# A change to a kernel

A Trainium2 kernel in raw Bass. Each change is traced through the code before it is run; then its result is given, and at the end why.

## The inputs

From the reference program:

~~~python
D_MODEL = 2048
BATCH = 1
SEQ = 256
DEPTH = 2
CHUNK = 64
MIX_A = D_MODEL
MIX_B = D_MODEL
MIX = MIX_A + MIX_B
H_A = 8
DV_A = MIX_A // H_A
DK_A = DV_A // 2
QK_A = H_A * DK_A
H_B = 8
DB = MIX_B // H_B
CONV_W = 4
LRU_C = 8.0
EPS = 1e-6
SEG_SIZES = [2 * QK_A, MIX_A, MIX_A, MIX_A, H_A, H_A, MIX_B, MIX_B]
SPLIT_AT = [int(s) for s in np.cumsum(SEG_SIZES)[:-1]]
N_IN = int(sum(SEG_SIZES))
DEPTH_2 = 4
N_MIXERS = 3
HEAD_DIM = 128
MIX_WIDTH = (3 * D_MODEL) // 4
MIX_HEADS = MIX_WIDTH // HEAD_DIM
MEM_WIDTH = D_MODEL // 4
MEM_HEADS = MEM_WIDTH // HEAD_DIM
BRANCH_WIDTH = MIX_WIDTH + MEM_WIDTH
N_MEM = 256
GMLP_GROUP = 128
Q_BLOCK = 128
DIFF_HEAD_DIM = HEAD_DIM // 2
REL_BUCKETS = 32
REL_MAX_DIST = 128
NEG = -1e30
A_IN = 2 * MIX_WIDTH + MEM_WIDTH + BRANCH_WIDTH
B_IN = 3 * MIX_WIDTH + MIX_HEADS + MEM_WIDTH + BRANCH_WIDTH
C_IN = 3 * MIX_WIDTH + MEM_WIDTH + BRANCH_WIDTH
N_A = (DEPTH_2 + 2) // 3
N_B = (DEPTH_2 + 1) // 3
N_C = DEPTH_2 // 3
def setup_inputs(seed=0):
    out = dict(first_inputs(seed))
    for name, value in second_inputs(seed + 1).items():
        if name != "x":
            out[name + "_2"] = value
    return out
def setup_inputs(seed=0):
    import zlib
    import numpy as np
    out = dict(_drawn_inputs(seed))
    spreads = {}
    factors = {'i_bias': 8.0,
     'head_norm_g': 4.263,
     'b_a': 8.0,
     'b_x': 8.0,
     'mem_norm_g_2': 8.0,
     'mem_q_norm_g_2': 8.0,
     'mem_k_norm_g_2': 8.0,
     'a_ln_g_2': 5.253,
     'a_ln_b_2': 8.0,
     'b_q_norm_g_2': 8.0,
     'b_k_norm_g_2': 8.0,
     'c_q_norm_g_2': 8.0,
     'c_k_norm_g_2': 7.994,
     'c_subln_g_2': 8.0}
    for name, (base, spread) in spreads.items():
        noise = np.random.default_rng([zlib.crc32(name.encode()), seed]).standard_normal(out[name].shape)
        drawn = base * np.exp(spread * noise) if base else spread * noise
        out[name] = __import__('jax').numpy.asarray(drawn.astype(out[name].dtype))
    for name, factor in factors.items():
        out[name] = (out[name] * factor).astype(out[name].dtype)
    return out
~~~

## The kernel

This version passes the check below. Parts that the changes do not touch are left out, as marked.

~~~python
from contextlib import ExitStack
import concourse.bass as bass
import numpy as np
from concourse import mybir
F32 = mybir.dt.float32
F32R = mybir.dt.float32r
ALU = mybir.AluOpType
ACT = mybir.ActivationFunctionType
AX = mybir.AxisListType
P = 128
D = 2048
S = 256
KT = D // P
CH = 512
NB = 8
KB = KT // NB
RING = 4
LEAD = 3
FIRST = 2
MEM_AT = (0, 2, 4, 6)
TBC = 16
EPS = 1e-6
HA = 8
DV = 256
COL_QK, COL_V, COL_O, COL_ZA = 0, 2048, 4096, 6144
COL_G = 8192
COL_XB = 8208
COL_ZB = 10256
MIXW = 1536
MH = 12
NG, HG, QC, LB, LW, BA, BX, LM = 0, 16, 32, 96, 112, 176, 192, 208
NPAR = 224
NG2, FGN, MQ, MK_, BQ, BK, CQ, CK, CS = 0, 64, 80, 84, 88, 89, 90, 91, 92
NPAR2 = 93
C_ID, C_TRI, C_CAUSAL, C_BLK, C_BMUL, C_ONE = 0, 128, 384, 768, 1152, 1280
N_CONST = C_ONE + 1
def bucket_onehot():
    oh = np.zeros((32, 384), np.float32)
    first = BUCKET_FIRST
    for r in range(383):
        rel = r - 255
        n = abs(rel)
        b = n if n < 8 else 8 + sum(n >= f for f in first)
        oh[(16 if rel > 0 else 0) + b, r] = 1.0
    return oh
BUCKET_FIRST = (12, 16, 23, 32, 46, 64, 91)
# ... lines 47 to 54 left out
    for base, m in ((C_CAUSAL, causal), (C_BLK, block)):
# ... lines 56 to 68 left out
        self.src, self.ready, self.dst, self.kt0, self.gain, self.store = src, ready, dst, kt0, gain, store
        self.rs, self.sub, self.taps, self.bias, self.to = rs, sub, taps, bias, to
        self.two, self.cols, self.weights = two, cols, weights
        self.hn, self.g, self.xt, self.chunk, self.at, self.pt, self.ms = hn, g, xt, chunk, at, pt, ms
        self.mode, self.bank, self.gives = mode, bank, gives
        self.times = times
        self.form, self.par, self.emptied, self.order = form, par, emptied, order
BANKS = {
# ... lines 77 to 83 left out
EMPTIED = {"hn": "hn_out", "vt": "vt_out", "cq": "cq_x", "cx": "cx_x", "mv": "mv_out", "to": "to_out",
           "gt": "gt_out", "zb": "zb_out", "ge": "ge_x", "ox": "ox_out"}
TIMES = {"tp_pe": 2, "tp_hi": 2, "tp_lo": 2, "ge_o": 2, "ge_x": 2, "ge_y": 2, "ge_t": 2}
class Plan:
    def __init__(self):
        self.slots = []
        self.at = {}
        self.chunks = 0
        self.blocks = 0
        self.emptier = [None, None]
    def here(self):
        return len(self.slots)
    def piece(self, slot, kind, **kw):
        p = Piece(kind, **kw)
        self.at.setdefault(slot, []).append(p)
        return p
    def empty(self, n):
        self.slots += [None] * n
    def chunk(self, weights, form, src, kind, need=None, order=None, **kw):
        par = self.chunks % 2
        c = Piece("chunk", weights=weights, form=form, src=src, par=par, emptied=self.emptier[par],
                  order=order or range(NB))
        self.chunks += 1
        for i in range(NB):
            self.slots.append((c, i, self.blocks, (need or {}).get(i)))
            self.blocks += 1
        c.done = self.blocks
        e = self.piece(self.here(), kind, chunk=c, **kw)
        self.emptier[par] = (EMPTIED[kind], e)
        return e
    def pair(self, a, b, ends, need=None):
        cs = []
        for weights, form, src, kind, kw in (a, b):
# ... lines 117 to 135 left out
        count, last, holder, used = {}, {}, {}, {}
# ... lines 137 to 153 left out
def make_plan():
    pl = Plan()
    def tp(slot, src, ready, dst, kt0, gain):
        return pl.piece(slot, "tp", src=src, ready=ready, dst=dst, kt0=kt0, gain=gain)
    def tiles(pieces, signal="tp_lo", where=(0, 2, 4, 6)):
        if signal == "tp_lo":
            return {i + h: (signal, p, h) for i, p in zip(where, pieces) for h in range(2)}
        return {i: (signal, p) for i, p in zip(where, pieces)}
    def gate_rows(slot, two):
        pl.piece(slot, "gates_row", two=two)
        for r in range(2):
            pl.piece(slot + 1 + r, "gates_ser", two=two, r=r)
        pl.piece(slot + 3, "gates_sum", two=two)
        if two:
            pl.piece(slot + 4, "gates_exp")
# ... lines 169 to 196 left out
    for l in range(2):
        base = pl.here()
        pl.piece(base + 1, "rs", dst="x")
        pl.piece(base + 4, "rx")
        for j in range(4):
            pl.chunk(("w_in", l, COL_QK + CH * j, 0), "feat", "u", "cq", need=tiles(xt) if j == 0 else None)
            for r in range(2):
                pl.piece(pl.here() + 1 + r, "conv", to="cq", r=r, l=l, taps=QC + 4 * j)
            pl.piece(pl.here() + 3, "cqs", j=j)
        pl.piece(base + 33, "gates_w", cols=16, weights=("w_in", l, COL_G))
        g = pl.piece(base + 36, "gates_mm", xt=xt[3])
        pl.piece(base + 39, "gates_in", g=g, l=l, two=True)
        gate_rows(base + 40, True)
        pl.piece(base + 50, "gates_col", g=g)
        ya, lr = [], []
        for p in range(4):
            pl.chunk(("w_in", l, COL_V + CH * p, 0), "tok", "u", "mv")
            pl.chunk(("w_in", l, COL_O + CH * p, 0), "tok", "u", "to")
            pl.chunk(("w_in", l, COL_ZA + CH * p, 0), "tok", "u", "gt")
            s = pl.here()
            for hh in range(2):
                ms = pl.piece(s + 1 + 2 * hh, "ms", l=l, h=2 * p + hh)
                pl.piece(s + 2 + 2 * hh, "mo", ms=ms, l=l, h=2 * p + hh, hh=hh)
            mf = pl.piece(s + 5, "mf", l=l, p=p)
            ya.append(tp(s + 8, "o", ("mf_out", mf), "y", 4 * p, ("par", l * NPAR + HG + 4 * p, 1)))
        def lru_in(p):
# ... lines 223 to 235 left out
        def lru_gate(p):
            pl.chunk(("w_in", l, COL_ZB + CH * p, 0), "feat", "u", "zb")
            pl.piece(pl.here() + 4, "lrz", l=l, p=p)
            lr.append(pl.piece(pl.here() + 5, "lry", l=l, p=p))
        pl.piece(pl.here() + 5, "load_wax", l=l, p=0)
        lru_in(0)
        for j in range(4):
            pl.chunk(("w_out", l, CH * j, 0), "tok", "y", "ox", j=j, store=False,
                     need=tiles(ya) if j == 0 else None)
        for p in range(4):
# ... lines 246 to 266 left out
    for i in range(4):
# ... lines 268 to 271 left out
        base = pl.here()
        pl.piece(base + 1, "load_kv", i=i)
        need = tiles(xt)
        def gate(grp):
            pl.chunk(w_in + (col_g + CH * grp, 0), "tok", "u", "gt")
        def queries(col, sub, gain, dst, need=None):
            hn = pl.chunk(w_in + (col, 0), "tok", "u", "hn", need=need, rs="x", sub=sub)
            pl.piece(pl.here() + 3, "qt", hn=hn, gain=gain, dst=dst, store=None)
        def attention(mode, grp, slot):
            late = mode == "C"
            for j in range(4):
# ... lines 283 to 297 left out
        if kind == "A":
            pl.piece(base + 3, "wst_in", a=i // 3)
            pl.piece(base + 20, "wst", a=i // 3, r=0)
            pl.piece(base + 21, "wst", a=i // 3, r=1)
            for j in range(3):
                pl.chunk(w_in + (MIXW + CH * j, 0), "tok", "u", "ge", to=("vg", j), need=need)
                pl.piece(pl.here() + 1, "lst", a=i // 3, j=j)
                need = None
            pl.piece(base + 3 + 4 * (i == 0), "rs", dst="x", times="f" if i == 0 else None)
            for j in range(3):
                pl.piece(pl.here() + 2 + j, "ln", a=i // 3, j=j)
# ... lines 309 to 316 left out
                ts.append(tp(pl.here() + 4, "o", ("sv_out", sv), "y", 4 * grp, None))
        else:
            queries(col_mq, 4, ("par2", MQ + i, "mem"), "qt", need=need)
            pl.piece(base + 3, "rs", dst="x")
            gate(3)
            tm = attention("mem", 3, pl.here() - NB + 4)
            if kind == "B":
                pl.piece(base + 5, "rx")
                pl.piece(base + 6, "gates_w", cols=MH, weights=("b_w_in_2", 0, 3 * MIXW))
                g = pl.piece(base + 9, "gates_mm", xt=xt[3])
                pl.piece(base + 12, "gates_in", g=g, l=2, two=False)
                gate_rows(base + 13, False)
            ts = []
            sub, gq, gk = (4, BQ, BK) if kind == "B" else (8, CQ, CK)
            for grp in range(3):
                queries(CH * grp, sub, ("par2", gq, kind), "qt")
                queries(MIXW + CH * grp, sub, ("par2", gk), "kt")
                pl.chunk(w_in + (2 * MIXW + CH * grp, 0), "tok", "u", "vt", rs="x", store=None)
                h = pl.here()
                gate(grp)
                ts.append(attention(kind, grp, h - 3 if kind == "B" else h - 4))
        need = tiles([ts[0], ts[1], tm, ts[2]])
        order = [0, 1, 2, 3, 6, 7, 4, 5]
        xt = []
        oxs = pl.pair(*((("w_out_2", i, CH * j, 0), "tok", "y", "ox", dict(j=j, store=i == 3, order=order))
# ... lines 342 to 352 left out
def log1p_poly(x, s, s2, acc, step, parts=(0, 1, 2)):
    def run(v):
        if 0 in parts:
            step(v.tensor_scalar(s, x, 2.0, None, ALU.add))
            step(v.reciprocal(s, s))
            step(v.tensor_tensor(s, s, x, ALU.mult))
            step(v.tensor_tensor(s2, s, s, ALU.mult))
            step(v.tensor_scalar(acc, s2, 1.0 / 19, None, ALU.mult))
        for part, ks in ((1, (17, 15, 13, 11)), (2, (9, 7, 5, 3))):
            for k in ks if part in parts else ():
                step(v.scalar_tensor_tensor(out=acc, in0=acc, scalar=1.0 / k, in1=s2, op0=ALU.add, op1=ALU.mult))
        if 2 not in parts:
            return
        step(v.scalar_tensor_tensor(out=acc, in0=acc, scalar=1.0, in1=s, op0=ALU.add, op1=ALU.mult))
        step(v.tensor_scalar(acc, acc, 2.0, None, ALU.mult))
    return run
def program(nc, A, out):
    pl = make_plan()
    V, SC_E, T, G = nc.vector, nc.scalar, nc.tensor, nc.gpsimd
    with ExitStack() as ctx:
        def sb(name, shape, dt=F32):
            return ctx.enter_context(nc.sbuf_tensor(name, shape, dt))
        def bank(name, n):
            return ctx.enter_context(nc.psum_tensor(name, [P, n, 512], F32))
        sems = {}
        def sem(name):
            if name not in sems:
                sems[name] = ctx.enter_context(nc.semaphore(name))
            return sems[name]
        RAW = sb("weights_raw", [P, RING, KB, CH])
        WH = sb("weights_hi", [P, RING, KB, CH], F32R)
        WL = sb("weights_lo", [P, RING, KB, CH], F32R)
        ACTS = {"u": (sb("u_hi", [P, KT, S], F32R), sb("u_lo", [P, KT, S], F32R)),
                "y": (sb("y_hi", [P, KT, S], F32R), sb("y_lo", [P, KT, S], F32R))}
        X = sb("x_rows", [P, 2, D])
        CST = sb("constants_sb", [P, N_CONST])
        PAR = sb("params_one", [P, 2 * NPAR])
        PAR2 = sb("params_two", [P, NPAR2])
        PARQ = sb("query_gains", [P, NPAR2])
        SM = sb("smalls", [P, 256])
        QKB = sb("qk_tiles", [P, 4096])
        W = sb("work", [P, 13824])
        ACC = bank("acc", 4)
        TR = bank("tr", 2)
        SCB = bank("sc", 1)
        NMB = bank("nm", 1)
        kvd = nc.dram_tensor("kv_scratch", [4, 2, P, 1024], F32).ap()
        tbd = nc.dram_tensor("bias_scratch", [MH, TBC, 384], F32).ap()
        def view(t, at, *dims):
            n = int(np.prod(dims))
            v = t[:, at:at + n]
            if len(dims) == 2:
                v = v.rearrange("p (a b) -> p a b", b=dims[1])
            if len(dims) == 3:
                v = v.rearrange("p (a b c) -> p a b c", b=dims[1], c=dims[2])
            return v
        ID = CST[:, C_ID:C_ID + P]
        ONE = CST[:, C_ONE:C_ONE + 1].to_broadcast([P, P])
        TZ = view(W, 0, 2, 512)
        SZ = view(W, 1024, 2, 512)
        O = view(W, 2048, 2, 512)
        JK = view(W, 3072, 512)
        VB4 = view(W, 3584, 2, 2, 257)
        TO = view(W, 4612, 2, 512)
        E = view(W, 5636, 384)
        PTM = view(W, 6020, 384)
        XP = view(W, 6404, 4, 259)
        CV = view(W, 7440, 4, 256)
        ZB = view(W, 8464, 4, 256)
        TRB = view(W, 9488, 4, 256)
        TIB = view(W, 10512, 4, 256)
        SQB = view(W, 11536, 4, 256)
        ZT = view(W, 12560, 4, 256)
        ROWS_L = view(W, 10512, 7, 256)
        WGR_L = view(W, 8464, KT, 16)
        QT = view(W, 3584, 4, 256)
        KTB = view(W, 4608, 4, 256)
        VB = view(W, 5632, 2, 512)
        WGR_B = view(W, 5632, KT, 16)
        WGH = ACTS["y"][0][:, 0:8].rearrange("p k (a b) -> p (k a) b", b=P)
        WGL = ACTS["y"][1][:, 0:8].rearrange("p k (a b) -> p (k a) b", b=P)
        SQ = view(W, 6656, 2, 512)
        NBUF = view(W, 7680, 2, 512)
        LBM = [view(W, 8704, 384), view(W, 12560, 384)]
        PB = [view(W, 9216, 512), view(W, 9728, 512)]
        PTB = view(W, 10240, 512)
        BT = [view(W, 10752, 256), view(W, 11008, 256)]
        BM = [view(W, 11264, 384), view(W, 11776, 384)]
        ROWS_B = view(W, 11776, 7, 256)
        TBV = view(W, 12560, 384)
        TBL = view(W, 12160, MH)
        OH = view(W, 12944, 384)
        LNG = view(W, 3584, MIXW)
        LNB = view(W, 5120, MIXW)
        UG = view(W, 4608, 2, 512)
        WS = view(W, 7680, MH, P)
        GX = [view(W, 9728, 512), TZ[:, 0]]
        GT = [view(W, 3072, 512), TZ[:, 1]]
        VG = view(W, 10752, 2, MIXW)
        WAX = view(QKB, 2048, 2, 4, 256)
        FG = view(QKB, 0, D)
        MK = view(QKB, 2048, 4, 256)
        MV = view(QKB, 3072, 2, 512)
        WT = view(QKB, 0, MH, P)
        BSR = view(QKB, 1536, P)
        BST = view(QKB, 1664, MH)
        DG = view(W, 5636, 2, P)
        DG_B = view(W, 9216, 2, P)
        RB = sb("rms_rows", [P, S])
        MGT = sb("mem_gains", [P, 16])
        MGR = view(W, 640, P)
        DECAY = sb("lru_decay", [P, 2, 16])
        at = [0]
        def small(n):
            at[0] += n
            return SM[:, at[0] - n:at[0]]
        SSQ = small(8)
        MS = small(2)
        RSTD = {"x": small(2), "m": small(2), "f": small(2)}
        HALF = {"x": small(2), "m": small(2), "f": small(2)}
        SS = small(16)
        PWH = small(16)
        TW = small(16)
        DEN = small(4)
        R4 = small(4)
        R2 = small(4)
        ST_FLAT = small(36)
        ST = ST_FLAT[:, 0:24].rearrange("p (a b) -> p a b", b=6)
        MVS = small(8).rearrange("p (a b) -> p a b", b=2)
        VV = small(4)
        PW4 = small(4)
        SC4 = small(4)
        GC = small(32)
        NMX = small(4)
        SMX = small(4)
        RR = small(4)
        NLAM = small(1)
        LAMS = small(2)
        MH_ = small(16)
        GB = small(6)
        def wait(eng, name, p):
            if isinstance(p, Piece):
                p = (p.n + 1) * TIMES.get(name, 1)
            if p:
                eng.wait_ge(sem(name), p)
        def ref(eng, r):
            if r is not None and len(r) == 3:
                half(eng, r[0], r[1], r[2])
            elif r is not None:
                wait(eng, r[0], r[1])
        def half(eng, name, p, h):
            eng.wait_ge(sem(name), 2 * p.n + h + 1)
        block = ctx.enter_context(nc.Block())
        def gate_cols(w, raw, cols):
            if cols == MH:
                return w[:, :, 0:MH], raw[:, :, 0:MH]
            return (w[:, :, 0:64].rearrange("p k (g c) -> p k g c", c=32)[:, :, :, 0:HA],
                    raw.rearrange("p k (g c) -> p k g c", c=HA))
        def w_rows(weights, row0, rows, cols):
            name, l, col = weights
            return A[name][l][row0:row0 + rows, col:col + cols]
        def done(p):
            return p.chunk.done
        def param(gain, k):
            if gain[0] == "mg":
                return MGT[:, gain[1] + k:gain[1] + k + 1]
            if gain[0] == "par":
                return PAR[:, gain[1] + k:gain[1] + k + 1]
            c = gain[1] + (k if gain[2] == 1 else 0)
            return PAR2[:, c:c + 1]
        def acc(p):
            return ACC[:, 2 * p.chunk.par:2 * p.chunk.par + 2, :]
        @block.sync
        def _(sp):
            sp.dma_start(CST[:, C_ID:C_ID + P], A["consts"][:, C_ID:C_ID + P]).then_inc(sem("id_in"), 16)
            mem = A["mem_2"][0].rearrange("(t p) d -> p t d", p=P)
            for n in range(pl.here()):
                slot = pl.slots[n]
                if slot:
                    c, i, b, _ = slot
                    if b in MEM_AT:
                        j = MEM_AT.index(b)
                        cs = slice(CH * j, CH * j + CH)
                        sp.dma_start(X[:, :, cs], mem[:, :, cs]).then_inc(sem("x_in%d" % j), 16)
                    if b >= RING:
                        sp.wait_ge(sem("lo_done"), b - RING + 1)
                    name, l, col, row = c.weights
                    src = w_rows((name, l, col), row + c.order[i] * KB * P, KB * P, CH)
                    sp.dma_start(RAW[:, b % RING], src.rearrange("(t p) n -> p t n", p=P)).then_inc(
                        sem("loaded%d" % (b % RING)), 16)
        @block.gpsimd
        def _(pool):
            G.memset(MH_, -0.5).then_inc(sem("pool_const"), 1)
            pool.wait_ge(sem("x_in1"), 16)
            PR = view(W, 0, 5, P)
# ... lines 548 to 567 left out
            for c, name in ((0, "i_bias"), (2, "f_bias")):
                pool.dma_start(GB[0:HA, c:c + 2], A[name].rearrange("l h -> h l"),
                               allow_slow_non_contiguous=True).then_inc(sem("par_in"), 16)
            pool.dma_start(GB[0:MH, 4:5], A["b_b_f_2"].rearrange("l h -> h l"),
                           allow_slow_non_contiguous=True).then_inc(sem("par_in"), 16)
            LAMB = view(W, 1024, 256)
            pool.dma_start(LAMB, bass.AP(tensor=A["c_lam_2"].tensor, offset=0, ap=[[0, P], [1, 256]])
# ... lines 575 to 580 left out
            def bias_in(h):
                for a in range(P // TBC):
                    pool.dma_start(BT[h % 2][TBC * a:TBC * a + TBC],
                                   bass.AP(tensor=tbd.tensor, offset=h * TBC * 384 + P - 1 - TBC * a,
                                           ap=[[383, TBC], [1, 256]])).then_inc(sem("bt_in%d" % (h % 2)), 16)
            def power(src, dst, ready, p, gives, extra=None):
                wait(pool, ready, p)
                G.tensor_tensor(dst, src, MH_[:, 0:src.shape[1]], ALU.pow).then_inc(sem(gives), 1)
            for n in range(pl.here()):
                for p in pl.at[n]:
# ... lines 591 to 645 left out
                    elif k == "wst_in":
                        wait(pool, "ox_out", p.last.get("ox"))
                        pool.dma_start(WS, A["a_w_s_2"][p.a].rearrange("h t s -> t h s")).then_inc(sem("ws_in"), 16)
                        wait(pool, "fn_out", 4)
                        pool.dma_start(BSR[0:MH], A["a_b_s_2"][p.a]).then_inc(sem("ws_in"), 16)
                    elif k == "cb":
                        pool.wait_ge(sem("tb_st"), 16)
# ... lines 653 to 655 left out
                        if p.n + 1 < MH:
                            if p.n:
                                pool.wait_ge(sem("cb_out"), p.n)
                            bias_in(p.n + 1)
                        wait(pool, "lg_l", p.last.get("lg"))
                        pool.wait_ge(sem("bt_in%d" % (p.n % 2)), 16 * (P // TBC) * (p.n // 2 + 1))
                        b, bm = BT[p.n % 2], BM[p.n % 2]
                        G.tensor_tensor(bm[:, 0:128], b[:, 128:256], CST[:, C_BLK:C_BLK + 128], ALU.add)
                        G.tensor_tensor(bm[:, 128:384], b, CST[:, C_BLK + 128:C_BLK + 384], ALU.add).then_inc(sem("cb_out"), 1)
        def stored(p):
            n_ = 0
            for q in ("qt", "vt"):
                r = p.last.get(q)
                while r is not None:
                    n_ += bool(r.store)
                    r = r.last.get(q)
            return n_
        @block.scalar
        def _(act):
            def split(b):
                act.wait_ge(sem("loaded%d" % (b % RING)), 16 * (b // RING + 1))
                if b >= RING:
                    act.wait_ge(sem("mm_done"), b - RING + 1)
                SC_E.activation(WH[:, b % RING], RAW[:, b % RING], ACT.Copy).then_inc(sem("hi_done"), 1)
            steps = [0]
            def step(ins):
                steps[0] += 1
                ins.then_inc(sem("act_step"), 1)
                act.wait_ge(sem("act_step"), steps[0])
            def tanh(dst, src, **kw):
                return SC_E.activation(dst, src, ACT.Tanh, **kw)
            act.dma_start(MGR[0:16], A["mem_norm_g_2"].rearrange("(k p) -> k p", p=P)).then_inc(sem("mg_in"), 16)
            for n in range(pl.here()):
# ... lines 689 to 696 left out
                for p in pl.at[n]:
# ... lines 698 to 766 left out
                    elif k == "tbias":
                        act.wait_ge(sem("tb_pe"), 1)
                        SC_E.activation(TBV[0:MH], NMB[0:MH, 0, 0:384], ACT.Copy).then_inc(sem("tb_out"), 1)
                    elif k == "cqs":
                        wait(act, "cq_c", p)
# ... lines 772 to 779 left out
                    elif k == "gates_row":
                        R = ROWS_L if p.two else ROWS_B
                        h = HA if p.two else MH
                        wait(act, "gl_a", p)
                        SC_E.activation(R[0:h, 2], R[0:h, 2], ACT.Exp, scale=-1.0).then_inc(sem("gl_e"), 1)
                    elif k == "gates_exp":
                        wait(act, "gl_b", last["gates_sum"])
                        SC_E.activation(ROWS_L[0:HA, 4], ROWS_L[0:HA, 4], ACT.Exp, scale=-1.0).then_inc(sem("gl_x"), 1)
                    elif k == "mv":
                        act.wait_ge(sem("mm_done"), done(p))
# ... lines 790 to 809 left out
                    elif k == "ms":
                        wait(act, "ms_arg", p)
                        wait(act, "gc_out", last["gates_col"])
                        SC_E.activation(E[:, 0:256], E[:, 0:256], ACT.Exp, scale=-1.0, bias=GC[:, p.h:p.h + 1])
                        SC_E.activation(E[:, 256:384], E[:, 256:384], ACT.Exp, scale=-1.0,
                                        bias=GC[:, 8 + p.h:9 + p.h]).then_inc(sem("ms_exp"), 1)
                    elif k == "lgate":
                        wait(act, "lw_pe", p)
# ... lines 818 to 859 left out
                    elif k == "pt":
                        wait(act, "pt_pe", p)
                        wait(act, "pv_pe", last.get("pv"))
                        n_ = 512 if p.mode == "mem" else 384
                        SC_E.activation(PTB[:, 0:n_], TR[:, 0, 0:n_], ACT.Copy).then_inc(sem("pt_out"), 1)
                    elif k == "ge":
                        act.wait_ge(sem("mm_done"), done(p))
# ... lines 867 to 883 left out
        def _(dve):
            steps = [0]
            def step(ins):
                steps[0] += 1
                ins.then_inc(sem("dve_step"), 1)
                dve.wait_ge(sem("dve_step"), steps[0])
            def split(b):
                dve.wait_ge(sem("hi_done"), b + 1)
                V.tensor_tensor(WL[:, b % RING], RAW[:, b % RING], WH[:, b % RING].bitcast(F32),
                                ALU.subtract).then_inc(sem("lo_done"), 1)
            def stt(dst, a, scalar, b, op0, op1):
                return V.scalar_tensor_tensor(out=dst, in0=a, scalar=scalar, in1=b, op0=op0, op1=op1)
            for n in range(pl.here()):
# ... lines 897 to 904 left out
                for p in pl.at[n]:
# ... lines 906 to 910 left out
                    elif k == "params":
                        dve.wait_ge(sem("par_pe"), 1)
                        V.tensor_copy(PAR[:, 0:4 * 112], TR[:, 0, 0:4 * 112])
                        step(V.tensor_copy(PAR2[:], TR[:, 1, 0:NPAR2]))
                        V.tensor_copy(SM[:, 250:251], TR[:, 1, 0:1]).then_inc(sem("par_out"), 1)
                        PL = PAR[:].rearrange("p (l c) -> p l c", l=2)
                        LM2 = view(W, 1280, 2, 16)
# ... lines 918 to 920 left out
                        LAMB = view(W, 1024, 4, 64)
# ... lines 922 to 929 left out
                    elif k == "params_log":
                        PL = PAR[:].rearrange("p (l c) -> p l c", l=2)
# ... lines 932 to 1023 left out
                    elif k == "cqs":
                        wait(dve, "cq_t", p)
                        stt(view(QKB, 1024 * p.j, 4, 256), TRB, 1.0, CV, ALU.add, ALU.mult).then_inc(sem("cq_out"), 1)
                    elif k == "gates_w":
                        wait(dve, "wg_hi", p)
# ... lines 1029 to 1032 left out
                    elif k == "gates_in":
                        wait(dve, "gm_pe", p.g)
                        wait(dve, "rx_out", last["rx"])
                        R = ROWS_L if p.two else ROWS_B
                        h = HA if p.two else MH
                        f0 = 32 if p.two else 0
                        c = 2 + p.l
                        if p.two:
                            V.tensor_tensor(R[0:h, 0], NMB[0:h, 0, 0:256], RB[0:h], ALU.mult)
                        step(V.tensor_tensor(R[0:h, 1], NMB[f0:f0 + h, 0, 0:256], RB[f0:f0 + h], ALU.mult))
                        if p.two:
                            V.tensor_scalar(R[0:h, 0], R[0:h, 0], GB[0:h, p.l:p.l + 1], None, ALU.add)
                        V.tensor_scalar(R[0:h, 1], R[0:h, 1], GB[0:h, c:c + 1], None, ALU.add).then_inc(sem("gr_in"), 1)
                        wait(dve, "gr_in", p)
                        stt(R[0:h, 2], R[0:h, 1], -1.0, R[0:h, 1], ALU.mult, ALU.max).then_inc(sem("gl_a"), 1)
                    elif k == "gates_row":
                        R = ROWS_L if p.two else ROWS_B
                        h = HA if p.two else MH
                        r = [R[0:h, j] for j in range(7)]
                        V.memset(r[6], 0.0)
                        wait(dve, "gl_e", p)
                        log1p_poly(r[2], r[3], r[4], r[5], step, (0,))(V)
                    elif k == "gates_ser":
                        R = ROWS_L if p.two else ROWS_B
                        h = HA if p.two else MH
                        r = [R[0:h, j] for j in range(7)]
                        log1p_poly(r[2], r[3], r[4], r[5], step, (1 + p.r,))(V)
                    elif k == "gates_sum":
                        R = ROWS_L if p.two else ROWS_B
                        h = HA if p.two else MH
                        r = [R[0:h, j] for j in range(7)]
                        step(stt(r[1], r[1], 0.0, r[5], ALU.min, ALU.subtract))
                        step(V.tensor_tensor_scan(r[2], r[1], r[6], 0.0, ALU.add, ALU.add))
                        if p.two:
                            step(V.tensor_tensor(r[0], r[0], r[2], ALU.subtract))
                            step(V.tensor_tensor_scan(r[3], r[0], r[0], 0.0, ALU.max, ALU.max))
                            V.tensor_tensor(r[4], r[2], r[3], ALU.add).then_inc(sem("gl_b"), 1)
                        else:
                            V.tensor_scalar(r[3], r[2], -1.0, None, ALU.mult).then_inc(sem("gl_b"), 1)
                    elif k == "gates_col":
                        wait(dve, "gc_pe", p)
                        V.tensor_copy(GC, TR[:, 0, 0:32]).then_inc(sem("gc_out"), 1)
                    elif k == "gt":
                        wait(dve, "gt_t", p)
                        for t in range(2):
                            i = stt(SZ[:, t], TZ[:, t], 1.0, acc(p)[:, t], ALU.add, ALU.mult)
                        i.then_inc(sem("gt_out"), 1)
                    elif k == "ms":
                        wait(dve, "ms_pe", p)
                        V.tensor_tensor(E[:, 0:256], TR[:, 0, 0:256], CST[:, C_TRI:C_TRI + 256], ALU.add)
                        V.tensor_tensor(E[:, 256:384], TR[:, 0, 128:256], CST[:, C_TRI:C_TRI + 128], ALU.add).then_inc(sem("ms_arg"), 1)
                        wait(dve, "ms_exp", p)
                        wait(dve, "mo_pe", last.get("mo"))
                        stt(PTM, SCB[:, 0, 0:384], 0.25 * float(DV // 2) ** -0.5, E, ALU.mult, ALU.mult).then_inc(sem("ms_p"), 1)
                    elif k == "mo":
                        wait(dve, "mo_pe", p)
                        wait(dve, "to_out", last["to"])
                        if p.hh == 0:
                            wait(dve, "tp_pe", last.get("tp"))
                        for t, ps in enumerate((NMB, SCB)):
                            c = slice(256 * p.hh, 256 * p.hh + 256)
                            stt(O[:, t, c], TO[:, t, c], 1.0, ps[:, 0, 0:256], ALU.add, ALU.mult)
                            i = V.tensor_copy(DEN[:, 2 * t + p.hh:2 * t + p.hh + 1], ps[:, 0, 256:257])
                        i.then_inc(sem("mo_out"), 1)
                    elif k == "mf":
                        wait(dve, "mo_out", last["mo"])
                        wait(dve, "gc_out", last["gates_col"])
                        for q in range(4):
                            i = V.bn_stats(ST[:, q], O[:, q // 2, (q % 2) * 256:(q % 2) * 256 + 256])
                        step(i)
                        for q in range(4):
                            V.bn_aggr(MVS[:, q], ST[:, q])
                        step(stt(R4, DEN, -1.0, DEN, ALU.mult, ALU.max))
                        ex = GC[:, 16:32].rearrange("p (a b) -> p a b", b=8)[:, :, 2 * p.p:2 * p.p + 2]
                        r4 = R4.rearrange("p (a b) -> p a b", b=2)
                        step(V.tensor_tensor(r4, r4, ex, ALU.max))
# ... lines 1109 to 1142 left out
                    elif k == "lrz":
                        wait(dve, "lrz_t", p)
                        wait(dve, "lr_out", last["lrs"])
                        step(stt(ZT, ZT, 1.0, ZB, ALU.add, ALU.mult))
                        stt(ZT, SQB, 0.25, ZT, ALU.mult, ALU.mult).then_inc(sem("lrz_y"), 1)
                    elif k == "lry":
                        wait(dve, "yb_hi", p)
# ... lines 1150 to 1157 left out
                    elif k == "fnorm":
                        dve.wait_ge(sem("fg_in"), 16)
                        wait(dve, "rs_hr", last["rs"])
                        wait(dve, "tp_pe", last["tp"])
                        cs = slice(CH * p.j, CH * p.j + CH)
                        for t in range(2):
                            i = stt(X[:, t, cs], X[:, t, cs], RSTD["f"][:, t:t + 1], FG[:, cs], ALU.mult, ALU.mult)
                        i.then_inc(sem("fn_out"), 1)
                    elif k == "lm":
                        wait(dve, "lm_pe", p)
                        V.tensor_reduce(NMX[:, 0:2], SCB[:, 0].rearrange("p (a b) -> p a b", b=256), AX.X, ALU.max,
                                        negate=True).then_inc(sem("lm_mx"), 1)
                    elif k == "lg":
                        wait(dve, "lg_pe", p)
                        wait(dve, "lg_exp", last["lg"].last.get("lg") if p.mode == "C" and p.n > MH else last.get("lg"))
                        src = (NMB if p.m else SCB)[:, 0, 0:384]
                        if p.mode == "B":
                            mask = CST[:, C_CAUSAL:C_CAUSAL + 384]
                        else:
                            mask = BM[p.h % 2]
                            dve.wait_ge(sem("cb_out"), p.h + 1)
                        lb, c = LBM[p.m], 2 * p.m
                        V.tensor_tensor(lb, src, mask, ALU.add).then_inc(sem("lg_l"), 1)
                        wait(dve, "lg_l", p)
                        V.tensor_reduce(NMX[:, c:c + 1], lb[:, 0:128], AX.X, ALU.max, negate=True)
                        V.tensor_reduce(NMX[:, c + 1:c + 2], lb[:, 128:384], AX.X, ALU.max, negate=True).then_inc(sem("lg_mx"), 1)
                    elif k == "pr":
                        q = p.at[-1]
                        wait(dve, q.kind + "_exp", q)
                        if p.mode == "C":
                            step(V.reciprocal(RR, SMX))
                            step(stt(RR[:, 2:4], RR[:, 2:4], NLAM, SMX[:, 0:2], ALU.mult, ALU.mult))
                            cs = (slice(0, 128), slice(128, 384))
                            for t in range(2):
                                i = stt(PB[0][:, cs[t]], PB[1][:, cs[t]], RR[:, 2 + t:3 + t], PB[0][:, cs[t]], ALU.mult, ALU.add)
                            i.then_inc(sem("pt_r"), 1)
                        else:
# ... lines 1195 to 1219 left out
                    elif k == "ge":
                        for t in range(2):
                            dve.wait_ge(sem("ge_x"), 2 * p.n + t + 1)
                            stt(GT[t], GT[t], 1.0 / 0.044715, GX[t], ALU.add, ALU.mult).then_inc(sem("ge_y"), 1)
                        for t in range(2):
                            dve.wait_ge(sem("ge_t"), 2 * p.n + t + 1)
                            dst = VG[:, t, CH * p.to[1]:CH * p.to[1] + CH] if p.to[0] == "vg" else UG[:, t]
                            stt(dst, GT[t], 1.0, GX[t], ALU.add, ALU.mult).then_inc(sem("ge_o"), 1)
                    elif k == "lst":
                        wait(dve, "ge_o", last["ge"])
# ... lines 1230 to 1273 left out
        def _(pe):
            def split3(dst, hi_l, lo_l, hi_r, lo_r, start, stop, **kw):
                T.matmul(dst, hi_l, hi_r, start=start, stop=False, **kw)
                T.matmul(dst, hi_l, lo_r, start=False, stop=False, **kw)
                return T.matmul(dst, lo_l, hi_r, start=False, stop=stop, **kw)
            for n in range(pl.here()):
                slot = pl.slots[n]
                if slot:
# ... lines 1282 to 1284 left out
                    ref(pe, need)
                    pe.wait_ge(sem("lo_done"), b + 1)
                    hi, lo = ACTS[c.src]
                    for t in range(KB):
# ... lines 1289 to 1301 left out
                for p in pl.at[n]:
# ... lines 1303 to 1305 left out
                    if k == "mgain":
                        pe.wait_ge(sem("id_in"), 16)
                        pe.wait_ge(sem("mg_in"), 16)
                        T.transpose(NMB[:, 0, 0:16], MGR[0:16], ID[0:16, 0:16]).then_inc(sem("mg_pe"), 1)
                    elif k == "params":
                        pe.wait_ge(sem("par_in"), 16 * N_PAR_DMA)
                        PR = view(W, 0, 5, P)
                        for j in range(4):
                            T.transpose(TR[:, 0, 112 * j:112 * j + 112], PR[0:112, j], ID[0:112, 0:112])
                        T.transpose(TR[:, 1, 0:NPAR2], PR[0:NPAR2, 4], ID[0:NPAR2, 0:NPAR2]).then_inc(sem("par_pe"), 1)
                    elif k in ("tp", "qt"):
                        if k == "tp":
                            ref(pe, p.ready)
                            src = O if p.src == "o" else X[:, :, CH * int(p.src[1]):CH * int(p.src[1]) + CH]
                        else:
                            wait(pe, "hn_out", p.hn)
                            src = NBUF
                        for j in range(4):
                            for t in range(2):
                                m = T.transpose(TR[:, j // 2, (j % 2) * 256 + t * P:(j % 2) * 256 + t * P + P],
                                                src[:, t, j * P:j * P + P], ID)
                            if j == 3 or (k == "tp" and j == 1):
                                m.then_inc(sem(k + "_pe"), 1)
                    elif k == "rx":
                        wait(pe, "rx_dg", p)
                        dg = DG if p.n < 2 else DG_B
                        for t in range(2):
                            m = T.matmul(NMB[:, 0, P * t:P * t + P], ONE, dg[:, t], start=True, stop=True)
                        m.then_inc(sem("rx_pe"), 1)
                    elif k == "tbias":
                        T.matmul(NMB[0:MH, 0, 0:384], TBL[0:32], OH[0:32], start=True,
                                 stop=True).then_inc(sem("tb_pe"), 1)
                    elif k == "gates_mm":
                        wait(pe, "wg_lo", p)
                        wait(pe, "tp_lo", p.xt)
                        hi, lo = ACTS["u"]
                        for kt in range(KT):
                            m = split3(NMB[:, 0, 0:S], WGH[:, kt], WGL[:, kt], hi[:, kt], lo[:, kt], kt == 0, kt == KT - 1)
                        m.then_inc(sem("gm_pe"), 1)
                    elif k == "gates_col":
                        wait(pe, "gl_x", p)
                        for q, r in enumerate((0, 4)):
                            for t in range(2):
                                m = T.matmul(TR[:, 0, 16 * q + 8 * t:16 * q + 8 * t + 8], ROWS_L[0:HA, r, P * t:P * t + P],
                                             ID[0:HA, 0:HA], start=True, stop=True)
                        m.then_inc(sem("gc_pe"), 1)
                    elif k == "ms":
                        wait(pe, "cq_out", last["cqs"])
                        wait(pe, "gl_x", last["gates_col"])
                        q, kk = QKB[:, 256 * p.h:256 * p.h + 256], QKB[:, 2048 + 256 * p.h:2048 + 256 * p.h + 256]
                        T.matmul(TR[:, 0, 0:256], ID[0:HA, p.h:p.h + 1].to_broadcast([HA, P]), ROWS_L[0:HA, 3],
                                 start=True, stop=True)
                        T.matmul(SCB[:, 0, 0:256], kk[:, 0:P], q, start=True, stop=True)
                        T.matmul(SCB[:, 0, 256:384], kk[:, P:256], q[:, P:256], start=True, stop=True).then_inc(sem("ms_pe"), 1)
                    elif k == "mo":
                        wait(pe, "ms_p", p.ms)
                        wait(pe, "mv_out", last["mv"])
                        T.matmul(NMB[:, 0, 0:257], PTM[:, 0:128], VB4[:, 0, p.hh], start=True, stop=True)
                        T.matmul(SCB[:, 0, 0:257], PTM[:, 128:256], VB4[:, 0, p.hh], start=True, stop=False)
                        T.matmul(SCB[:, 0, 0:257], PTM[:, 256:384], VB4[:, 1, p.hh], start=False, stop=True).then_inc(sem("mo_pe"), 1)
                    elif k == "lgate":
                        wait(pe, "cx_c", last["cx"])
                        pe.wait_ge(sem("wax_in"), 32 * (p.n // 2 + 1))
                        for f in range(4):
                            h, jt = f // 2, f % 2
                            for it in range(2):
                                m = T.matmul(TR[:, h, 256 * jt:256 * jt + 256], WAX[:, p.w, 2 * h + it, jt * P:jt * P + P],
                                             CV[:, 2 * h + it], start=it == 0, stop=it == 1)
                        m.then_inc(sem("lw_pe"), 1)
                    elif k in ("lm", "lg"):
                        wait(pe, "qt_out", last["qt"])
                        if k == "lm":
                            pe.wait_ge(sem("kv_in"), 32 * (p.i + 1))
                            for t in range(2):
                                m = T.matmul(SCB[:, 0, 256 * t:256 * t + 256], QT[:, p.j, P * t:P * t + P], MK[:, p.j],
                                             start=True, stop=True)
                        else:
                            d0, d1 = (0, P) if p.mode == "B" else (64 * p.m, 64 * p.m + 64)
                            dst = (NMB if p.m else SCB)[:, 0]
                            if p.mode == "B":
                                wait(pe, "gl_b", last["gates_sum"])
                            for t in range(2):
                                nk = P * (t + 1)
                                cs = dst[:, P * t:P * t + nk]
                                m = T.matmul(cs, QT[d0:d1, p.j, P * t:P * t + P], KTB[d0:d1, p.j, 0:nk], start=True,
                                             stop=p.mode == "C")
                                if p.mode == "B":
                                    pick = ID[0:MH, p.h:p.h + 1]
                                    T.matmul(cs, pick.to_broadcast([MH, P]), ROWS_B[0:MH, 3, 0:nk], start=False, stop=False)
                                    m = T.matmul(cs, ROWS_B[0:MH, 2, P * t:P * t + P], pick.to_broadcast([MH, nk]),
                                                 start=False, stop=True)
                        m.then_inc(sem(k + "_pe"), 1)
                    elif k == "pt":
                        if p.mode == "C":
                            wait(pe, "pt_r", p.pt)
                        else:
                            wait(pe, p.at[0].kind + "_exp", p.at[0])
                        for q in range(4 if p.mode == "mem" else 3):
                            m = T.transpose(TR[:, 0, P * q:P * q + P], PB[0][:, P * q:P * q + P], ID)
                        m.then_inc(sem("pt_pe"), 1)
                    elif k == "pv":
                        wait(pe, "pt_out", p.pt)
                        if p.mode == "mem":
                            vv, parts = MV, ((0, ((0, 0), (1, 1))), (1, ((2, 0), (3, 1))))
                        else:
                            wait(pe, "vt_out", last["vt"])
                            vv, parts = VB, ((0, ((0, 0),)), (1, ((1, 0), (2, 1))))
                        for t, terms in parts:
                            for e, (blk, kt) in enumerate(terms):
                                m = T.matmul(NMB[:, 0, P * t:P * t + P], PTB[:, P * blk:P * blk + P],
                                             vv[:, kt, P * p.j:P * p.j + P], start=e == 0, stop=e == len(terms) - 1)
                        m.then_inc(sem("pv_pe"), 1)
                    elif k == "wst":
                        pe.wait_ge(sem("ws_in"), 32 * (p.a + 1))
                        for j in range(8 - 4 * p.r):
                            m = T.transpose(TR[:, j // 4, P * (j % 4):P * (j % 4) + P], WS[:, 8 * p.r + j], ID)
                        if p.r:
                            m = T.matmul(TR[:, 1, 0:MH], BSR[0:MH], ID[0:MH, 0:MH], start=True, stop=True)
                        m.then_inc(sem("ws_pe"), 1)
                    elif k == "sv":
                        wait(pe, "ln_out", last["ln"])
                        wait(pe, "ws_out", last["wst"])
                        for t, ps in enumerate((SCB, NMB)):
                            for j in range(4):
# ... lines 1430 to 1432 left out
HEAD = 128
LAM_INIT = 0.8 - 0.6 * float(np.exp(-0.3 * 2))
N_PAR_DMA = 26
_INS = ["x", "norm_g", "w_in", "i_bias", "f_bias", "qk_conv", "head_norm_g", "lru_conv_w", "lru_conv_b", "w_a",
# ... lines 1437 to 1440 left out
def kernel(**inputs):
# ... lines 1442 to 1448 left out
    for name, a in given.items():
        arrays[f"in_{name}_dram"] = a
        args[name] = nc.dram_tensor(f"in_{name}_dram", a.shape, mybir.dt.from_np(a.dtype), kind="ExternalInput").ap()
    out = nc.dram_tensor("out_dram", (1, S, D), F32, kind="ExternalOutput").ap()
# ... lines 1453 to 1456 left out
~~~

## The check

Each version is built for the chip and then run in the instruction-level simulator with its race detector on. The run must end, and the outputs must be finite and agree with the reference within bounds. A version can fail by a data race, a semaphore race, a deadlock, NaN or inf, wrong values, a read of memory that it has not written, or a refusal by the build. The simulator fills memory that was never written with NaN and refuses most reads of bytes that still belong to an earlier tile.

## Change 1, to the kernel above

~~~diff
--- before.py
+++ after.py
@@ -207,7 +207,7 @@
         g = pl.piece(base + 36, "gates_mm", xt=xt[3])
         pl.piece(base + 39, "gates_in", g=g, l=l, two=True)
         gate_rows(base + 40, True)
-        pl.piece(base + 50, "gates_col", g=g)
+        pl.piece(base + 50, "gates_col", g=g, two=True)
         ya, lr = [], []
         for p in range(4):
             pl.chunk(("w_in", l, COL_V + CH * p, 0), "tok", "u", "mv")
@@ -326,6 +326,7 @@
                 g = pl.piece(base + 9, "gates_mm", xt=xt[3])
                 pl.piece(base + 12, "gates_in", g=g, l=2, two=False)
                 gate_rows(base + 13, False)
+                pl.piece(base + 18, "gates_col", g=g, two=False)
             ts = []
             sub, gq, gk = (4, BQ, BK) if kind == "B" else (8, CQ, CK)
             for grp in range(3):
@@ -1050,6 +1051,7 @@
                         h = HA if p.two else MH
                         r = [R[0:h, j] for j in range(7)]
                         V.memset(r[6], 0.0)
+                        step(V.memset(R[:, 3], 0.0))
                         wait(dve, "gl_e", p)
                         log1p_poly(r[2], r[3], r[4], r[5], step, (0,))(V)
                     elif k == "gates_ser":
@@ -1071,7 +1073,12 @@
                             V.tensor_scalar(r[3], r[2], -1.0, None, ALU.mult).then_inc(sem("gl_b"), 1)
                     elif k == "gates_col":
                         wait(dve, "gc_pe", p)
-                        V.tensor_copy(GC, TR[:, 0, 0:32]).then_inc(sem("gc_out"), 1)
+                        if p.two:
+                            V.tensor_copy(GC, TR[:, 0, 0:32]).then_inc(sem("gc_out"), 1)
+                        else:
+                            gc = GC.rearrange("p (t h) -> p t h", h=16)[:, :, 0:MH]
+                            V.tensor_copy(gc, TR[:, 0, 0:32].rearrange("p (t h) -> p t h", h=16)[:, :, 0:MH]
+                                          ).then_inc(sem("gc_out"), 1)
                     elif k == "gt":
                         wait(dve, "gt_t", p)
                         for t in range(2):
@@ -1177,7 +1184,13 @@
                             mask = BM[p.h % 2]
                             dve.wait_ge(sem("cb_out"), p.h + 1)
                         lb, c = LBM[p.m], 2 * p.m
-                        V.tensor_tensor(lb, src, mask, ALU.add).then_inc(sem("lg_l"), 1)
+                        if p.mode == "B":
+                            wait(dve, "gc_out", last["gates_col"])
+                            stt(lb[:, 0:128], src[:, 0:128], GC[:, p.h:p.h + 1], mask[:, 0:128], ALU.add, ALU.add)
+                            stt(lb[:, 128:384], src[:, 128:384], GC[:, 16 + p.h:17 + p.h], mask[:, 128:384],
+                                ALU.add, ALU.add).then_inc(sem("lg_l"), 1)
+                        else:
+                            V.tensor_tensor(lb, src, mask, ALU.add).then_inc(sem("lg_l"), 1)
                         wait(dve, "lg_l", p)
                         V.tensor_reduce(NMX[:, c:c + 1], lb[:, 0:128], AX.X, ALU.max, negate=True)
                         V.tensor_reduce(NMX[:, c + 1:c + 2], lb[:, 128:384], AX.X, ALU.max, negate=True).then_inc(sem("lg_mx"), 1)
@@ -1343,17 +1356,23 @@
                             m = split3(NMB[:, 0, 0:S], WGH[:, kt], WGL[:, kt], hi[:, kt], lo[:, kt], kt == 0, kt == KT - 1)
                         m.then_inc(sem("gm_pe"), 1)
                     elif k == "gates_col":
-                        wait(pe, "gl_x", p)
-                        for q, r in enumerate((0, 4)):
+                        if p.two:
+                            wait(pe, "gl_x", p)
+                            for q, r in enumerate((0, 4)):
+                                for t in range(2):
+                                    m = T.matmul(TR[:, 0, 16 * q + 8 * t:16 * q + 8 * t + 8],
+                                                 ROWS_L[0:HA, r, P * t:P * t + P], ID[0:HA, 0:HA], start=True, stop=True)
+                        else:
+                            wait(pe, "gl_b", last["gates_sum"])
                             for t in range(2):
-                                m = T.matmul(TR[:, 0, 16 * q + 8 * t:16 * q + 8 * t + 8], ROWS_L[0:HA, r, P * t:P * t + P],
-                                             ID[0:HA, 0:HA], start=True, stop=True)
+                                m = T.matmul(TR[:, 0, 16 * t:16 * t + MH], ROWS_B[0:MH, 2, P * t:P * t + P],
+                                             ID[0:MH, 0:MH], start=True, stop=True)
                         m.then_inc(sem("gc_pe"), 1)
                     elif k == "ms":
                         wait(pe, "cq_out", last["cqs"])
                         wait(pe, "gl_x", last["gates_col"])
                         q, kk = QKB[:, 256 * p.h:256 * p.h + 256], QKB[:, 2048 + 256 * p.h:2048 + 256 * p.h + 256]
-                        T.matmul(TR[:, 0, 0:256], ID[0:HA, p.h:p.h + 1].to_broadcast([HA, P]), ROWS_L[0:HA, 3],
+                        T.matmul(TR[:, 0, 0:256], ID[:, p.h:p.h + 1].to_broadcast([P, P]), ROWS_L[:, 3],
                                  start=True, stop=True)
                         T.matmul(SCB[:, 0, 0:256], kk[:, 0:P], q, start=True, stop=True)
                         T.matmul(SCB[:, 0, 256:384], kk[:, P:256], q[:, P:256], start=True, stop=True).then_inc(sem("ms_pe"), 1)
@@ -1390,9 +1409,7 @@
                                 m = T.matmul(cs, QT[d0:d1, p.j, P * t:P * t + P], KTB[d0:d1, p.j, 0:nk], start=True,
                                              stop=p.mode == "C")
                                 if p.mode == "B":
-                                    pick = ID[0:MH, p.h:p.h + 1]
-                                    T.matmul(cs, pick.to_broadcast([MH, P]), ROWS_B[0:MH, 3, 0:nk], start=False, stop=False)
-                                    m = T.matmul(cs, ROWS_B[0:MH, 2, P * t:P * t + P], pick.to_broadcast([MH, nk]),
+                                    m = T.matmul(cs, ID[:, p.h:p.h + 1].to_broadcast([P, P]), ROWS_B[:, 3, 0:nk],
                                                  start=False, stop=True)
                         m.then_inc(sem(k + "_pe"), 1)
                     elif k == "pt":
~~~

### Trace

1. The diff, hunk by hunk.
 - Plan: `gates_col` in the two recurrent layers gains `two=True`. A third `gates_col` (`two=False`) is added at `base + 18` of the B layer.
 - DVE `gates_row`: adds `step(V.memset(R[:, 3], 0.0))`, all 128 partitions of row 3 of ROWS_L or ROWS_B.
 - DVE `gates_col`: the `two=False` form copies TR[:,0] columns 0..11 and 16..27 into the same columns of GC and increments `gc_out`.
 - DVE `lg`: mode B uses two `stt` with GC scalars and a new wait on `gc_out`. Mode C is unchanged.
 - PE `gates_col`: a branch reading ROWS_B row 2 after `gl_b`, into TR bank 0.
 - PE `ms`: the selector matmul contracts 128 partitions instead of 8.
 - PE `lg`: the row 2 matmul is removed. The row 3 matmul contracts 128 partitions and closes the group.

2. Slots and counts. `gate_rows(base + 13, False)` puts the row at 13, the series at 14 and 15, and the sum at 16. `gates_col` at 18 follows. The first B attention group has h = base+16+24 = base+40, and its slot argument is h-3 = base+37, later than 18. `gates_col` has n = 0, 1, 2, so the third needs `gc_pe` 3 and `gc_out` 3. `gates_sum` also has n = 0, 1, 2 and `gl_b` rises once per piece, so `wait(pe, "gl_b", last["gates_sum"])` is for 3. The old `wait(pe, "gl_x", p)` remains in the two=True branch, for 1 and 2, matching `gates_exp`. The third piece does not wait for a nonexistent `gl_x` 3. `two` is a stored attribute of Piece. The counts agree.

3. Does the new piece create a cycle? PE at slot 18 needs DVE's slot 16. DVE's earlier work needs PE pieces at slots up to 16, which PE has already issued. DVE at slot 18 needs `gc_pe`, whose matmuls need only `gl_b` and the free TR bank. Its earlier holders, such as `qt` or a mem `pt`, are emptied by pieces listed earlier on the other engines. No printed edge runs backwards.

4. Is TR bank 0 protected from the mem attention's transposes? `qt` is at base+11 and the mem attention starts from base+12, so `pt` pieces can be near slot 18. The bank waits come from BANKS and `close`, whose lines are left out. They are keyed by kind, and `gates_col` is an existing kind that ends with `gc_out`. The printed lines keep that ending: the copy is the sole TR reader and carries `gc_out`. The unseen part gives no evidence of a fault.

5. PE values for B. For t=0, lhsT is ROWS_B[0:12, 2, 0:128] and rhs is ID[0:12, 0:12], giving [128,12] at TR columns 0..11. For t=1 the result is at columns 16..27. Both matmuls use start=True on disjoint columns with nothing accumulated afterwards, so clearing the bank's bits is harmless (the Trainium skill, PSUM page, says that only bits are cleared, not data). DVE copies 2 x 12 columns, exactly those written. GC columns 12..15 and 28..31 are skipped and not read for p.h up to 11. The reads `p.h` and `16 + p.h` match t=0 and t=1.

6. Is row 2 final at `gl_b`? In `gates_sum`, the scan into r[2] is stepped, then r[3] = -r[2] carries `gl_b`. Row 2 is therefore complete. Nothing printed rewrites W 12288..12544 before slot 18.

7. Logit algebra. Formerly: QK + (-F_key) by row 3, + F_query by row 2. Now row 3 gives -F_key, and `stt` adds GC, which holds F at query P*t + partition. The score layout is 0..127 for t=0 and 128..383 for t=1, as the two slices have it. The mask is added last in the same slices. For h=11, t=1 the scalar is GC column 27, written in step 5. The accumulation group is QK with start=True and stop False in mode B, then the selector with stop=True; `m` is that last matmul, so `lg_pe` follows it. The values are preserved.

8. DVE `lg` synchronization. Each `stt` has one PSUM tensor, an SBUF mask and an SBUF pointer scalar, all fp32. Only one tensor comes from PSUM, as required. The first has no increment; does `wait(dve, "lg_l", p)` cover it? The Trainium skill's PSUM page states that the VectorE queue is strict FIFO, and the vector page describes the pipe draining before the next operation starts. The semaphore is on the second, so the first has finished too. ACT's release of lb is still awaited through `lg_exp` before either write. GC has `gc_out` >= 3 before its read as a scalar, so the stale-scalar warning is met.

9. Rewriting GC. Its earlier ACT readers are `ms` exps, whose completion DVE awaited through `ms_exp`. `mf` reads it on DVE itself, followed by stepped instructions. Nothing reads it concurrently at base+18.

10. Are partitions beyond the gates' rows zero when read? For ROWS_L, row 3 is W 11280..11535. The memset is stepped, then log1p, the scans and the running maximum write partitions 0..7 only. The final maximum becomes row 3. Between base+40 and the last `ms`, views touching these bytes are TIB, used by the LRU that is planned after all four head pairs, and views of the second program. TRB ends at 10512, ZB at 9488, E and PTM lie below 6404. In layer 1 the memset repeats and clears old TIB contents.

11. ROWS_B row 3 is W 12544..12799. Overlaps are SQB, which ends at 12559, LBM[1] at 12560..12943, TBV at 12560, ZT, and VG. If B used p.m=1, LBM[1] would already overwrite row 3 in partitions 0..11, which every `lg` reads; the attention lines are left out, but such use contradicts the passing version. TBV writes only 0..11, likewise live rows. OH begins at 12944 and misses row 3. BM[1] ends at 12160. VG belongs to A. The other 116 partitions stay zero on what is printed.

12. Can the early, wider memset race with prior users? It precedes `wait(dve, "gl_e", p)`, but ACT there touches row 2 only. For B, the previous VG readers on PE precede `gates_mm`, and DVE awaited `gm_pe` at base+12 before this memset. For ROWS_L in layer 1, rows 0 to 2 overlap the same TIB and were already written at `gates_in`, behind the same chain. For layer 0, PR and LAMB sit below 1536. No open access appears.

13. Selector arithmetic. ID[:, h] broadcast to [128,128] picks partition h; other products are 0 times 0. ID was fully loaded as [128,128], and K=128, M=128, N up to 256 fit the array and bank. The stale-NaN question closes because the memset covers every extra partition.

14. Weighing. The riskiest access is PE's full-partition read of ROWS_B row 3. It is closed by `step(V.memset(R[:, 3], 0.0))`, followed by `gl_b`. The remaining doubt is bank bookkeeping in omitted lines. The forecast is a pass.

Verdict before the run: it passes the check (chance of passing: 86 in 100).

### Result

The version passed the check. It also gave the right result on a Trainium2 chip.

## Why change 1 passed

A near version failed with a data race:

~~~text
RaceCondition: Single-core race (core 0)
WRITE(work) without proper synchronization with prior op WRITE(work) which is DVE instruction #293, but this WRITE is only synchronized with DVE instructions through #290.
Prior Instruction I-8323 : DVE Memset out=[dt.float32@work_set+11280:[[13824, 128], [1, 256]]] mode=Const constant=0 
[cut]
~~~

From that version to this one:

~~~diff
--- before.py
+++ after.py
@@ -1052,5 +1052,5 @@
                         r = [R[0:h, j] for j in range(7)]
                         V.memset(r[6], 0.0)
-                        V.memset(R[:, 3], 0.0)
+                        step(V.memset(R[:, 3], 0.0))
                         wait(dve, "gl_e", p)
                         log1p_poly(r[2], r[3], r[4], r[5], step, (0,))(V)
~~~

The widened matmuls read all 128 partitions of row 3: `ROWS_L[:, 3]` in `ms`, and `ROWS_B[:, 3, 0:nk]` in `lg`. The gate arithmetic writes only 8 or 12 of them. A zero selector row does not cancel a NaN, so the other partitions need finite values. `step(V.memset(R[:, 3], 0.0))` supplies them.

The same row is also scratch. `log1p_poly(r[2], r[3], r[4], r[5], step, (0,))` passes `r[3]` as `s`, and its first instruction, `step(v.tensor_scalar(s, x, 2.0, None, ALU.add))`, overwrites the live partitions. `step` increments `dve_step` and waits for that count, so the memset completes first.

The near version lacked that step. Its message names the memset at offset 11280, which is 10512 + 3·256, row 3 of `ROWS_L`, with DVE #293 beyond the synchronized #290. The later write is cut off; it is likely this `tensor_scalar`. `wait(dve, "gl_e", p)` waits for ACT and does not cover the memset.

The deciding rule comes from the message: program order on DVE does not order two overlapping writes for the checker. The Trainium skill's vector page warns about same-engine read after write. The near version on a chip: not run.

Later, the stepped scans and `gl_b`, followed by `gl_x` for `ms`, order row 3 before PE reads it.

The trace in hindsight. The forecast was right. Step 10 decided it, with "The memset is stepped, then log1p", and step 13 used the zeroed partitions. One clause is false: step 13 says that the other products are "0 times 0". That holds only for the cleared partitions; the other live gate partitions of row 3 give 0 times a finite value, which is still zero, so the conclusion stands. Steps 10 and 12 never stated that `s` in `log1p_poly` is `r[3]`, so the overlap of two DVE writes, the hazard the near version met, was passed over without being examined. Step 12 tested the memset only against earlier users and ACT. Step 4 rested on left-out bank bookkeeping, step 3 on an unprinted claim about emptied holders, and step 11 on unprinted attention lines and on the passing kernel. The passing result settles those doubts for this program.

To carry over. When a full-partition clear is added to a row that same-engine code then uses as scratch, check that a wait or an explicit drain orders the clear before the first overlapping write, as well as that it covers every partition a widened matmul reads.
